# A change to a kernel

A Trainium2 kernel in raw Bass. Each change is traced through the code before it is run; then its result is given, and at the end why.

## The inputs

From the reference program:

~~~python
D_MODEL = 1024
BATCH = 1
SEQ = 512
DEPTH = 2
HEAD_DIM = 64
ROPE_THETA = 10000.0
NORM_EPS = 1e-6
BLOCK = 128
A_HEADS = 6
IDX_HEADS = 8
IDX_DIM = 64
TOPK_MAX = 256
B_GROUPS = ((128, 1), (512, 4), (2048, 16))
B_HEADS_PER_GROUP = 4
B_HEADS = B_HEADS_PER_GROUP * len(B_GROUPS)
C_HEADS = 8
C_KV_HEADS = 2
C_WINDOW = 128
N_BRANCHES = 3
D_FF = 4 * D_MODEL
IN_WIDTHS = (A_HEADS * HEAD_DIM, HEAD_DIM, HEAD_DIM,
             IDX_HEADS * IDX_DIM, IDX_DIM, IDX_HEADS,
             B_HEADS * HEAD_DIM, B_HEADS * HEAD_DIM, B_HEADS * HEAD_DIM,
             C_HEADS * HEAD_DIM, C_KV_HEADS * HEAD_DIM, C_KV_HEADS * HEAD_DIM,
             N_BRANCHES * D_MODEL)
IN_WIDTH = sum(IN_WIDTHS)
CTX_LEN = 256
GRID_W = 64
FOURIER_WIDTH = D_MODEL // 4
N_FOURIER_HEADS = 4
FOURIER_HEAD_DIM = FOURIER_WIDTH // N_FOURIER_HEADS
V_HEAD_DIM = 64
QK_NOPE_DIM = 64
QK_ROPE_DIM = 32
QK_HEAD_DIM = QK_NOPE_DIM + QK_ROPE_DIM
MLA_WIDTH = N_MLA_HEADS * V_HEAD_DIM
N_MOD = 6
def setup_inputs(seed=0):
    out = dict(first_inputs(seed))
    for name, value in second_inputs(seed + 1).items():
        if name != "x":
            out[name + "_2"] = value
    return out
def setup_inputs(seed=0):
    import zlib
    import numpy as np
    out = dict(_drawn_inputs(seed))
    spreads = {}
    factors = {'idx_k_norm': 3.43,
     'sinks': 8.0,
     'ctx_2': 3.958,
     'g_mix_2': 8.0,
     'b_fourier_2': 8.0,
     'g_q_a_2': 8.0,
     'g_kv_a_2': 8.0,
     'g_ffn_2': 6.681,
     'b_dw_2': 6.765,
     'g_final_2': 2.822}
    for name, (base, spread) in spreads.items():
        noise = np.random.default_rng([zlib.crc32(name.encode()), seed]).standard_normal(out[name].shape)
        drawn = base * np.exp(spread * noise) if base else spread * noise
        out[name] = __import__('jax').numpy.asarray(drawn.astype(out[name].dtype))
    for name, factor in factors.items():
        out[name] = (out[name] * factor).astype(out[name].dtype)
    return out
~~~

## The kernel

This version passes the check below. Parts that the changes do not touch are left out, as marked.

~~~python
from contextlib import ExitStack
import numpy as np
import concourse.bass as bass
from concourse import mybir
P = 128
F32 = mybir.dt.float32
F32R = mybir.dt.float32r
I32 = mybir.dt.int32
ACT = mybir.ActivationFunctionType
ALU = mybir.AluOpType
AX = mybir.AxisListType
D = 1024
KT = D // P
T = 512
QB = T // P
DEPTH = 2
HD = 64
# ... lines 18 to 22 left out
TWO_PI = 2.0 * np.pi
ROUND = 1.5 * 2.0 ** 23
A_HEADS, IDX_HEADS, B_HPG, C_HEADS = 6, 8, 4, 8
# ... lines 26 to 32 left out
COL_CK = COL_CQ + C_HEADS * HD
# ... lines 34 to 42 left out
IT_A = IT_IDX + (QB - 1) * IDX_HEADS
IT_B = IT_A + QB * A_HEADS
IT_C = IT_B + QB * B_HPG
ITEMS1 = IT_C + QB * C_HEADS
SX_A, SX_B, SX_C, SOFTS1 = 0, QB * A_HEADS, QB * (A_HEADS + B_HPG), QB * (A_HEADS + B_HPG + C_HEADS)
GROUPS1 = 3 * QB
NORMS1 = 2
# ... lines 50 to 55 left out
def shape_constants():
    q = np.arange(P)[:, None]
    s = np.arange(P)[None, :]
    ok = lambda m: np.where(m, 0.0, NEG).astype(np.float32)
    causal = ok(s <= q)
    free = np.zeros((P, 3 * P), np.float32)
# ... lines 62 to 65 left out
    masks = np.concatenate(parts, axis=1)
    half = HD // 2
    inv = (np.float32(10000.0) ** (-np.arange(half, dtype=np.float32) / np.float32(half))).astype(np.float32)
    inv = np.tile(inv, 4)[:, None]
# ... lines 70 to 76 stand in the diff
HG = 4
FQ, FKV = 384, 128
FF2 = 2816
SM = QH ** -0.5
# ... lines 81 to 86 left out
def tiles2(l):
# ... lines 88 to 90 left out
    for c, (_, pairs, _) in enumerate(FFN_CHUNKS):
# ... lines 92 to 104 left out
def win_steps(l):
# ... lines 106 to 108 left out
    for side, n, c0 in pieces(l, True):
        out.append(("norm", f"mix{l}{side}", KT, n, c0))
# ... lines 111 to 116 left out
    for side, n, c0 in pieces(l):
        out.append(("norm", f"q{l}{side}", 3, n, c0))
# ... lines 119 to 122 left out
    for side, n, c0 in pieces(l, True):
        out.append(("norm", f"kv{l}{side}", 1, n, c0))
# ... lines 125 to 137 left out
def norms2():
    k, n, out = (DEPTH * NORMS1 + 1) * KT, DEPTH * NORMS1 + 1, {}
# ... lines 140 to 165 left out
def shape_constants_2():
    n_freq = RH // 4
    inv = (np.float32(10000.0) ** (-np.arange(n_freq, dtype=np.float32) / np.float32(n_freq))).astype(np.float32)
    t = np.arange(T)
    rows, cols = (t // 64).astype(np.float32), (t % 64).astype(np.float32)
    ang = np.concatenate([rows[:, None] * inv, cols[:, None] * inv], axis=1).astype(np.float32)
    cos, sin = np.cos(ang.astype(np.float64)).T, np.sin(ang.astype(np.float64)).T
    table = np.zeros((P, T))
    table[64:96] = np.concatenate([cos, cos])
    table[96:128] = np.concatenate([-sin, sin])
    table = table.astype(np.float32)
    ropes = np.stack([table * np.float32(SM), table], axis=1)
    def dft(n, reps=1):
        a = 2.0 * np.pi * ((np.arange(n)[:, None] * np.arange(n)[None, :]) % n) / n
# ... lines 180 to 182 left out
    chan = np.concatenate([two(c64), two(s64)], axis=1).astype(np.float32)
    pos = []
    for n in (T, TC):
        c, s_ = dft(n)
        scale = 1.0 / np.sqrt(n * 64.0)
        both = np.stack([c * scale, -s_ * scale], axis=1)
        pos.append(both.reshape(n // P, P, 2, n).transpose(1, 0, 2, 3).reshape(P, -1).astype(np.float32))
    return {"c_ropes": ropes.reshape(P, 2 * T), "c_dft": np.concatenate([chan, *pos], axis=1)}
class Names:
    pass
def place(nc, at, name, shape, dt=F32):
    return nc.alloc_sbuf_tensor_at(name, shape, dt, offset=at), (at + 4 * int(np.prod(shape[1:])) + 31) // 32 * 32
def slab_of(c, l=0, per_layer=0, i=0, step=0):
    return l * per_layer + c + i * step, c % 2, l * (per_layer // 2) + c // 2 + i * (step // 2)
def two_stacks(nc, io, out):
    m, s = Names(), Names()
    with ExitStack() as ctx:
        at = 16512
        m.hT, at = place(nc, at, "hT", [P, KT, T])
        m.wst, at = place(nc, at, "wst", [P, 2, SLAB])
        m.whi, at = place(nc, at, "whi", [P, 2, SLAB], F32R)
# ... lines 204 to 213 stand in the diff
        m.sinT, at = place(nc, at, "sinT", [P, T])
        m.masks, at = place(nc, at, "masks", [P, MASKS])
        a_area = at
        m.AQ, at = place(nc, at, "AQ", [P, 3, T])
        m.AK, at = place(nc, at, "AK", [P, T])
        m.IQ, at = place(nc, at, "IQ", [P, 4, T])
        m.IK, at = place(nc, at, "IK", [P, T])
        m.VA, at = place(nc, at, "VA", [P, QB, HD])
        m.IW, at = place(nc, at, "IW", [P, QB, IDX_HEADS])
        m.CQ, at = place(nc, at, "CQ", [P, 4, T])
        m.CK, at = place(nc, at, "CK", [P, T])
        m.VC, at = place(nc, at, "VC", [P, QB, 2 * HD])
        ma_area = at
        m.MA, at = place(nc, at, "MA", [P, 1152])
        m.ikraw, _ = place(nc, ma_area, "ikraw", [P, T])
        m.iknorm, _ = place(nc, ma_area + 2048, "iknorm", [P, T])
        m.OB, _ = place(nc, ma_area, "OB", [P, QB, 4 * HD])
        m.OC, _ = place(nc, a_area, "OC", [P, QB, 8 * HD])
        m.OA, _ = place(nc, a_area + 8192, "OA", [P, QB, 6 * HD])
        m.mh, _ = place(nc, a_area, "mh", [P, KT, T], F32R)
        m.ml, _ = place(nc, a_area + 16384, "ml", [P, KT, T], F32R)
        b_area = at
        assert a_area + 32768 <= b_area
        m.BQK, at = place(nc, at, "BQK", [P, 12, T])
        m.VB, at = place(nc, at, "VB", [P, QB, 12 * HD])
        m.oh, _ = place(nc, b_area, "oh", [P, 9, T], F32R)
        m.ol, _ = place(nc, b_area + 18432, "ol", [P, 9, T], F32R)
# ... lines 241 to 256 stand in the diff
        m.rows, _ = place(nc, work + 4096, "rows", [P, 2, 256])
        m.sg, _ = place(nc, work, "sg", [P, 6, T])
        m.mt, _ = place(nc, work + 12288, "mt", [P, 2, T])
        m.mtmp, _ = place(nc, work + 16384, "mtmp", [P, T])
        m.ur, _ = place(nc, work, "ur", [P, 2, T])
        m.us, _ = place(nc, work + 4096, "us", [P, 2, T])
        m.of, _ = place(nc, work + 8192, "of", [P, 2, T])
        m.sq, _ = place(nc, work + 10368, "sq", [P, 2, T])
        m.vT, _ = place(nc, work + 10368, "vT", [P, 2, T])
        m.cosR, _ = place(nc, work + 14464, "cosR", [P, T])
        m.sinR, _ = place(nc, work + 16512, "sinR", [P, T])
        m.rik, _ = place(nc, work + 18560, "rik", [P, T])
        m.posi, _ = place(nc, work, "posi", [P, T], I32)
# ... lines 270 to 275 stand in the diff
        m.sm2, at = place(nc, at, "sm2", [P, SMALL2])
        m.mod, at = place(nc, at, "mod", [P, 6, KT, 2])
        m.G, at = place(nc, at, "G", [P, 2, KT, 2])
        m.ropes, at = place(nc, at, "ropes", [P, 2, T])
        base2 = at
        m.fT, at = place(nc, at, "fT", [P, 2, TA])
        o_area = at
        m.O2, at = place(nc, at, "O2", [P, 6, KH * VH])
        m.cqr, _ = place(nc, o_area, "cqr", [P, 3, TA])
        m.ckvr, _ = place(nc, o_area + 9216, "ckvr", [P, TA])
        m.krr, _ = place(nc, o_area + 12288, "krr", [P, 2, TA])
        m.f2h, _ = place(nc, o_area, "f2h", [P, 2, TA], F32R)
        m.f2l, _ = place(nc, o_area + 6144, "f2l", [P, 2, TA], F32R)
        c_area = at
        m.cqh, at = place(nc, at, "cqh", [P, 3, TA], F32R)
        m.cql, at = place(nc, at, "cql", [P, 3, TA], F32R)
        m.ckvh, at = place(nc, at, "ckvh", [P, TA], F32R)
        m.ckvl, at = place(nc, at, "ckvl", [P, TA], F32R)
        m.dft, _ = place(nc, c_area, "dft", [P, 2 * P + QB * 2 * T + 2 * 2 * TC])
        w2_area = at
        m.P2, at = place(nc, at, "P2", [P, 2, TA])
        m.PT2, at = place(nc, at, "PT2", [P, 2, TA])
        m.qs2, at = place(nc, at, "qs2", [P, 2, P])
        m.rt, at = place(nc, at, "rt", [P, 2, T])
        m.den2, at = place(nc, at, "den2", [P, 2, HG])
        m.rden2, at = place(nc, at, "rden2", [P, HG])
        m.nmax2, at = place(nc, at, "nmax2", [P, 2])
        assert at <= 229344, at
        m.AB, _ = place(nc, w2_area, "AB", [P, QB, 2, 2 * P])
        m.f2, _ = place(nc, w2_area + 8192, "f2", [P, 2, T])
        x_area = 16512 + 4 * (KT * T + 6 * SLAB)
        m.Q4, _ = place(nc, x_area, "Q4", [P, HG, TA])
        m.K4, _ = place(nc, x_area + 12288, "K4", [P, HG, TA])
        m.V4, _ = place(nc, x_area + 24576, "V4", [P, 6, HG * VH])
        m.gh, at = place(nc, base2, "gh", [P, KT, TA], F32R)
        m.gl, at = place(nc, at, "gl", [P, KT, TA], F32R)
        m.cg, at = place(nc, at, "cg", [P, T])
        m.cv, at = place(nc, at, "cv", [P, T])
        m.sgl, at = place(nc, at, "sgl", [P, T])
        m.gu, at = place(nc, at, "gu", [P, T])
        m.ot2, at = place(nc, at, "ot2", [P, 2, T])
        assert at <= 229344, at
        n_area = w2_area
        m.sq2, _ = place(nc, n_area, "sq2", [P, 2, T])
        m.sum2, _ = place(nc, n_area + 12288, "sum2", [P, TA])
        m.xn2, _ = place(nc, n_area + 4096, "xn2", [P, 2, T])
        m.rstd2, _ = place(nc, n_area + 8192, "rstd2", [P, T])
        psum = ctx.enter_context(nc.psum_tensor("psum", [P, 8 * 512], F32))
        ps = [psum[:, 512 * b:512 * (b + 1)] for b in range(8)]
        ident, ones = m.cst[:, 0:P], m.cst[:, P:2 * P]
        inv, sign = m.cst[:, 256:257], m.cst[:, 257:258]
        def sem(name):
            return ctx.enter_context(nc.semaphore(name))
        s.consts_in, s.pos_in = sem("consts_in"), sem("pos_in")
# ... lines 330 to 334 left out
        s.swap_ready, s.rope_done = sem("swap_ready"), sem("rope_done")
# ... lines 336 to 350 left out
        s.o_ready = sem("o_ready")
        s.ot_done, s.of_ready = sem("ot_done"), sem("of_ready")
        s.oh_ready, s.ol_ready = sem("oh_ready"), sem("ol_ready")
# ... lines 354 to 362 stand in the diff
        s.r_ready, s.r_used = sem("r_ready"), sem("r_used")
        s.h_squared = sem("h_squared")
        s.sm2_in, s.ctx_in = sem("sm2_in"), sem("ctx_in")
# ... lines 366 to 390 left out
        @block.sync
        def _(sp):
            sp.dma_start(m.sm1[:, :], io["small_1"]).then_inc(s.gain_in, 16)
# ... lines 394 to 402 stand in the diff
                    sp.wait_ge(s.hi_ready, 2 * i + slot + 1)
                    sp.wait_ge(s.lo_ready, 2 * i + slot + 1)
                    sp.dma_start(m.wst[:, slot, :],
                                 io["weights"][bass.ds(2 * i + slot, 1)].rearrange("a p n -> p (a n)")
                                 ).then_inc(s.loaded[slot], 16)
            sp.wait_ge(s.final_ready, 1)
            sp.dma_start(out, m.hT[:, :, :]).then_inc(s.out_done, 16)
            sp.wait_ge(s.out_done, 16)
        @block.gpsimd
        def _(pool):
            def stage(item, parity, g, tile_ap, row0, qb):
                if g == 0:
                    pool.wait_ge(s.s_done, item + 1)
                return nc.gpsimd.tensor_copy(
                    m.qs[row0:row0 + HD, parity, g, :],
# ... lines 418 to 423 stand in the diff
                item0 = l * ITEMS1
                hold(pool, s.rope_done, l * ROPES1 + ROPES1 + 2)
                for qb in range(1, QB):
                    with pool.Fori(0, IDX_HEADS // 2) as i:
                        for par in range(2):
                            item = item0 + IT_IDX + (qb - 1) * IDX_HEADS + 2 * i + par
                            stage(item, par, 0, pick(m.IQ, i), par * HD, qb).then_inc(s.q_staged, 1)
                for qb in range(QB):
                    with pool.Fori(0, A_HEADS // 2) as i:
                        for par in range(2):
                            item = item0 + IT_A + qb * A_HEADS + 2 * i + par
                            stage(item, par, 0, pick(m.AQ, i), par * HD, qb).then_inc(s.q_staged, 1)
                for qb in range(QB):
                    with pool.Fori(0, B_HPG // 2) as i:
                        for par in range(2):
                            item = item0 + IT_B + qb * B_HPG + 2 * i + par
                            for g in range(3):
                                last = stage(item, par, g, pick(m.BQK, 2 * g + i), par * HD, qb)
                            last.then_inc(s.q_staged, 1)
                for qb in range(QB):
                    with pool.Fori(0, C_HEADS // 2) as i:
                        for par in range(2):
                            item = item0 + IT_C + qb * C_HEADS + 2 * i + par
                            stage(item, par, 0, pick(m.CQ, i), par * HD, qb).then_inc(s.q_staged, 1)
            for l in range(DEPTH):
                with pool.Fori(0, 3) as hg:
                    hold(pool, s.acc_free, tiles2(l)["hg"] - FREE_OFF + (24 if l == 0 else 20) * (hg + 1) + 4)
                    for n, (qb, j, side) in enumerate(items2(l)):
# ... lines 452 to 456 left out
        def _(pe):
# ... lines 458 to 460 left out
            def columns_tile(bank, slot, kts, col, rh, rl, k0=0, late=()):
                for n, k in enumerate(kts):
# ... lines 463 to 482 left out
            def norm_sums(norm):
                hold(pe, s.sq_ready, (norm + 1) * KT)
                pe.matmul(ps[4][:, :], ones, m.sq[:, 1, :], start=True, stop=True).then_inc(s.sq_used, KT)
            class Group:
                def __init__(self, branch, qb, l):
                    first_item, first_soft, heads = ((IT_A, SX_A, A_HEADS), (IT_B, SX_B, B_HPG),
                                                     (IT_C, SX_C, C_HEADS))[branch]
# ... lines 490 to 502 left out
                def turn(self, i, par):
# ... lines 504 to 509 left out
                    for b, c in enumerate(blocks):
                        last = pe.transpose(ps[bank + b // 4][:, (b % 4) * P:(b % 4 + 1) * P],
                                            m.S[:, par, c:c + P], ident)
                    last.then_inc(s.t_done, 1)
                def weighted(self, i, par):
# ... lines 515 to 519 left out
                    for b, v in enumerate(vs):
# ... lines 521 to 551 left out
            for l in range(DEPTH):
# ... lines 553 to 557 left out
                v = FR_A
                for sl in range(5):
                    slab_split(slab0 + SL_A + sl)
                    for t in range(1 if sl == 4 else 2):
# ... lines 562 to 568 stand in the diff
                        v += 1
                bank_free(v)
                hold(pe, s.vt_ready, 2 * l + 1)
                for j in range(2):
                    for b in range(QB):
                        c = (QB * j + b) * HD
                        last = pe.transpose(ps[v % 4][:, c:c + HD], m.vT[HD:P, j, b * P:(b + 1) * P],
                                            m.cst[HD:P, HD:P])
# ... lines 577 to 585 left out
                pe.matmul(ps[4][0:HD, :], m.cst[0:HD, P:P + HD], m.iknorm[0:HD, :], start=True, stop=True
                          ).then_inc(s.ik_stat, 1)
                pe.wait_ge(s.rstd_ready, l + 1)
                for b in range(QB):
                    last = pe.matmul(ps[5][:, b:b + 1], m.rstd[:, b * P:(b + 1) * P], m.cst[:, 0:1],
# ... lines 591 to 615 left out
                for b in range(QB):
                    last = pe.transpose(ps[v % 4][:, b * P:(b + 1) * P], m.vT[:, 0, b * P:(b + 1) * P], ident)
# ... lines 618 to 625 left out
                            pe.wait_ge(s.r_ready, l * IT_A + IT_IDX + (qb - 1) * IDX_HEADS + 2 * i + par + 1)
                            n = (qb + 1) * P
                            pe.matmul(ps[par][:, 0:n], m.qs[:, par, 0, :], m.IK[:, 0:n], start=True, stop=True
                                      ).then_inc(s.s_done, 1)
# ... lines 630 to 643 stand in the diff
                rows_of(0, 0)
                with pe.Fori(0, ADA_SLABS // 2 - 1) as i:
                    rows_of(i, 1)
# ... lines 647 to 655 left out
                for n, g in enumerate(groups):
# ... lines 657 to 680 left out
                for j in range(9):
                    src, c = (m.OA, j) if j < 3 else (m.OB, j - 3) if j < 5 else (m.OC, j - 5)
                    pe.wait_ge(s.of_ready, l * 9 + j + 1)
                    for b in range(QB):
                        last = pe.transpose(ps[4 + j % 2][:, b * P:(b + 1) * P], src[:, b, c * P:(c + 1) * P], ident)
                    last.then_inc(s.ot_done, 1)
                hold(pe, s.of_ready, (l + 1) * 9 + 2)
                with pe.Fori(0, 2) as jp:
                    for half in range(2):
# ... lines 690 to 699 left out
                        for b, (kts, k0) in enumerate((((0, 1, 2), 0), ((3, 4), 0), ((0, 1, 2, 3), 5))):
# ... lines 701 to 716 left out
                def up(q, i):
                    for sl in range(2):
                        slab_split(slab0 + SL_MLP + 8 * q + 2 * i + sl)
                        for t in range(2):
                            first = isinstance(q, int) and q == i == sl == t == 0
                            late = [(k, s.x_ready, (l * NORMS1 + 1) * KT + k + 1) for k in range(KT)] if first else ()
# ... lines 723 to 725 left out
                            if first:
                                norm_sums(l * NORMS1 + 1)
# ... lines 728 to 763 left out
            def sums2(name, kt, n):
                k0 = NORMS2[name][0]
                if summed(name):
                    c0 = T if name[-1] == "1" else 0
                    pe.wait_ge(s.sq_ready, k0 + kt)
                    pe.matmul(ps[4][:, 0:n], ones, m.sum2[:, c0:c0 + n], start=True, stop=True).then_inc(s.sq_used, kt)
# ... lines 770 to 780 left out
            for l in range(DEPTH):
# ... lines 782 to 923 left out
                for c, (_, pairs, first) in enumerate(FFN_CHUNKS):
# ... lines 925 to 955 left out
        def _(act):
            def split(slab, slot, turn, tiles):
# ... lines 958 to 960 left out
                act.activation(m.whi[:, slot, :], m.wst[:, slot, :], ACT.Copy).then_inc(s.hi_ready, 1)
            def swap_halves(rope, tile_count, src, rows=P):
# ... lines 963 to 965 left out
                for a in range(0, rows, 64):
                    act.activation(m.xs[a:a + 32, rope[1], :], src[a + 32:a + 64, :], ACT.Copy)
                    last = act.activation(m.xs[a + 32:a + 64, rope[1], :], src[a:a + 32, :], ACT.Copy)
                last.then_inc(s.swap_ready, 1)
            def norm(n):
                act.wait_ge(s.var_ready, n + 1)
                act.activation(m.rstd[:, :], m.rstd[:, :], ACT.Sqrt).then_inc(s.std_ready, 1)
            def head(k, gain):
                act.activation(m.xh[:, k, :], m.hT[:, k, :], ACT.Copy, scale=m.sm1[:, gain + k:gain + k + 1]
                               ).then_inc(s.xh_ready, 1)
            def exponentials(group, i, par):
# ... lines 977 to 980 left out
                act.activation(m.S[:, par, 0:width], m.S[:, par, 0:width], ACT.Exp, bias=m.nmax[:, par:par + 1],
                               scale=-1.0, accum_out=m.den[:, (branch * QB + qb) % 2, bass.ds(col, 1)]
                               ).then_inc(s.exp_ready, 1)
            def copies(group, i, par):
# ... lines 985 to 990 left out
                for b in range(0, nb, 4):
                    w = min(4, nb - b) * P
                    last = act.activation(m.PT[:, par, b * P:b * P + w], ps[bank + b // 4][:, 0:w], ACT.Copy)
                last.then_inc(s.t_copied, 1)
            def soft_of(branch, qb):
# ... lines 996 to 1000 left out
                return SX_C + qb * C_HEADS, near + 1, near // P
# ... lines 1002 to 1012 left out
                if k % 2 == 0:
                    act.wait_ge(s.h_in[k // 2], 16)
                head(k, 0)
# ... lines 1016 to 1022 stand in the diff
            act.wait_ge(s.angles, 2)
            act.activation(m.sinT[:, :], m.ang[:, :], ACT.Sin).then_inc(s.tables, 1)
            for l in range(DEPTH):
# ... lines 1026 to 1037 stand in the diff
                        for t in range(2):
                            j = 2 * sl + t
                            swap_halves((rope0 + RP_B + 4 * i + j, (RP_B + j) % 2), tile0 + TL_B + 4 * i + j + 1,
                                        ps[(FR_B + j) % 4])
                        next_split(SL_B + sl, TL_B + 2 * sl + 2 + 4 * i, i, 2)
                act.wait_ge(s.ik_var, l + 1)
                act.activation(m.rik[0:HD, :], m.rik[0:HD, :], ACT.Sqrt).then_inc(s.ik_std, 1)
# ... lines 1045 to 1054 left out
                for qb in range(1, QB):
                    with act.Fori(0, IDX_HEADS // 2) as i:
                        for par in range(2):
# ... lines 1058 to 1061 left out
                            act.activation(m.R[:, par, 0:n], ps[par][:, 0:n], ACT.Relu, scale=float(HD ** -0.5)
                                           ).then_inc(s.r_ready, 1)
                with act.Fori(0, ADA_SLABS // 2) as i:
                    for slot in range(2):
# ... lines 1066 to 1072 stand in the diff
                group_l = lambda soft: l * SOFTS1 + soft
                groups = [(branch, qb) for branch in range(3) for qb in range(QB)]
                pairs_of = lambda group: (A_HEADS, B_HPG, C_HEADS)[group[0]] // 2
                for n, g in enumerate(groups):
# ... lines 1077 to 1088 left out
                for j in range(9):
                    act.wait_ge(s.ot_done, l * 9 + j + 1)
                    act.wait_ge(s.ol_ready, l * 9 + j - 1) if j >= 2 else None
                    act.activation(m.of[:, j % 2, :], ps[4 + j % 2][:, :], ACT.Copy).then_inc(s.of_ready, 1)
                    act.drain()
                    act.activation(m.oh[:, j, :], m.of[:, j % 2, :], ACT.Copy).then_inc(s.oh_ready, 1)
                with act.Fori(0, 2) as jp:
                    for half in range(2):
# ... lines 1097 to 1106 left out
                        for t in range(2):
                            act.wait_ge(s.mt_ready, l * 8 + 4 * jp + 2 * half + t + 2)
                            act.activation(m.mh[:, bass.ds(4 * jp + 2 * half + t, 1), :].rearrange("p a n -> p (a n)"),
                                           m.mt[:, t, :], ACT.Copy).then_inc(s.mh_ready, 1)
# ... lines 1111 to 1116 left out
                norm(l * NORMS1 + 1)
# ... lines 1118 to 1134 left out
            norm(DEPTH * NORMS1)
# ... lines 1136 to 1139 left out
            def heads2(name, kt, n, dst, shift=None):
                k0 = NORMS2[name][0]
                for k in range(kt):
                    act.wait_ge(s.xn_ready, k0 + k + 1 - X_OFF)
                    src = m.xn2[:, (k0 + k) % 2, 0:n]
                    if shift is None:
                        ins = act.activation(dst(k), src, ACT.Copy)
                    else:
                        ins = act.activation(dst(k), src, ACT.Identity, bias=shift(k))
# ... lines 1149 to 1151 left out
            act.wait_ge(s.sq_ready, (DEPTH * NORMS1 + 1) * KT)
            act.dma_start(m.sm2[:, :], io["small_2"]).then_inc(s.sm2_in, 16)
            act.dma_start(m.cT[:, :, :], io["ctx_t"]).then_inc(s.ctx_in, 16)
            act.dma_start(m.ropes[:, :, :].rearrange("p a n -> p (a n)"), io["c_ropes"]).then_inc(s.ctx_in, 16)
# ... lines 1156 to 1159 left out
            for l in range(DEPTH):
# ... lines 1161 to 1218 left out
                act.dma_start(m.dft[:, :], io["c_dft"]).then_inc(s.dft_in, 16)
                n = 12 * l
                for j in range(6):
                    for side, w, _ in lat_con:
# ... lines 1223 to 1225 left out
                        act.activation(m.ot2[:, n % 2, 0:w], ps[6 + n % 2][:, 0:w], ACT.Copy).then_inc(s.ot2_copied, 1)
                        act.drain()
                        act.activation(x_dst(side)(2 + j), m.ot2[:, n % 2, 0:w], ACT.Copy).then_inc(s.oth_ready, 1)
                        n += 1
                n, f = (0, 0) if l == 0 else (12, 4)
                for side, w, c0 in lat_con:
# ... lines 1232 to 1237 left out
                    for c in range(2):
# ... lines 1239 to 1241 left out
                        act.activation(m.f2[:, c, 0:w], ps[6 + c][:, 0:w], ACT.Copy).then_inc(s.f2_copied, 1)
                        act.drain()
                        act.activation(m.f2h[:, c, c0:c0 + w], m.f2[:, c, 0:w], ACT.Copy).then_inc(s.f2h_ready, 1)
# ... lines 1245 to 1259 left out
                for c, (pair0, pairs, first) in enumerate(FFN_CHUNKS):
                    with act.Fori(0, pairs // 2) as i:
                        for sl in range(2):
                            for side, n, c0 in lat_con:
# ... lines 1264 to 1279 left out
                                act.activation(m.sgl[:, 0:n], m.cg[:, 0:n], ACT.Silu).then_inc(s.silu_ready, 1)
                                hold(act, s.gu_ready, at + 2)
                                act.activation(m.gh[:, bass.ds(u, 1), c0:c0 + n].rearrange("p a n -> p (a n)"),
                                               m.gu[:, 0:n], ACT.Copy).then_inc(s.gh_ready, 1)
# ... lines 1284 to 1288 left out
        def _(dve):
            STT, TT, TS = nc.vector.scalar_tensor_tensor, nc.vector.tensor_tensor, nc.vector.tensor_scalar
            def split(slab, slot):
                dve.wait_ge(s.hi_ready, slab + 3)
                TT(m.wlo[:, slot, :], m.wst[:, slot, :], m.whi[:, slot, :].bitcast(F32), ALU.subtract
                   ).then_inc(s.lo_ready, 1)
            def rotate(rope, src, dests, cos, sin, rows=P, frees=None):
                dve.drain()
                dve.wait_ge(s.swap_ready, rope[0] + 1)
                xs = m.xs[0:rows, rope[1], :]
                ins = TT(m.xc[0:rows, :], src[0:rows, :], cos[0:rows, :], ALU.mult)
                if frees:
                    ins.then_inc(s.acc_free, frees)
                TT(xs, xs, sin[0:rows, :], ALU.mult)
                dve.drain()
                for r0, r1, dst in dests:
                    ins = TT(dst, m.xc[r0:r1, :], m.xs[r0:r1, rope[1], :], ALU.add)
# ... lines 1306 to 1308 left out
            def squares(h):
                dve.drain()
                TT(m.sq[:, 0, :], h, h, ALU.mult)
                dve.drain()
                TT(m.sq[:, 1, :], m.sq[:, 1, :], m.sq[:, 0, :], ALU.add)
            def stats(n, split_between=None):
# ... lines 1315 to 1318 left out
                TS(m.rstd[:, :], ps[4][:, :], 1.0 / D, EPS, ALU.mult, ALU.add).then_inc(s.var_ready, 1)
# ... lines 1320 to 1322 left out
            def tail(n, k, gain):
                dve.wait_ge(s.xh_ready, n * KT + k + 1)
                STT(m.xl[:, k, :], m.hT[:, k, :], m.sm1[:, gain + k:gain + k + 1], m.xh[:, k, :].bitcast(F32),
                    ALU.mult, ALU.subtract).then_inc(s.x_ready, 1)
            def attention(item0, soft0, pairs, segs, width, parts, normalize_before, sink=None):
                def item(i, par):
# ... lines 1329 to 1331 left out
                    nmax = m.nmax[:, par:par + 1]
                    hold(dve, s.s_done, item0 + 2 * i + par + 3)
                    if sink is not None:
                        least = m.S[:, par, width - 1:width]
                        nc.vector.tensor_copy(least, sink(par, i))
                        dve.drain()
                    for bank, c0, w, mask in segs(par):
                        ins = nc.vector.tensor_tensor_reduce(
                            m.S[:, par, c0:c0 + w], ps[bank][:, 0:w], mask, -(HD ** -0.5), least, ALU.add, ALU.min,
                            nmax)
                        least = nmax
# ... lines 1343 to 1353 left out
                normalize_before()
                with dve.Fori(1, pairs) as i:
                    for par in range(2):
# ... lines 1357 to 1362 stand in the diff
                   ps[6 + group % 2][:, 0:heads * HD].rearrange("p (h d) -> p h d", d=HD),
                   m.rden[:, 0:heads].unsqueeze(2).broadcast_to([P, heads, HD]), ALU.mult).then_inc(s.o_ready, 1)
                dve.drain()
# ... lines 1366 to 1376 left out
            dve.sem_inc(s.xn_ready, DEPTH * NORMS1 * KT)
            split(0, 0)
            dve.wait_ge(s.gain_in, 16)
            for k in range(KT):
# ... lines 1381 to 1412 stand in the diff
                TT(m.BQK[:, 0:half, :], m.BQK[:, 0:half, :], m.BQK[:, half:2 * half, :], ALU.add)
                dve.drain()
                half //= 2
            TT(m.sq[:, 1, :], m.BQK[:, 0, :], m.BQK[:, 1, :], ALU.add)
            dve.wait_ge(s.tables, 2)
            TS(m.sinT[:, :], m.sinT[:, :], sign, None, ALU.mult)
            dve.drain()
            for l in range(DEPTH):
                slab0, tile0, rope0 = l * SLABS1, l * TILES1, l * ROPES1
                stats(l * NORMS1)
                TT(m.cosR[:, :], m.cosT[:, :], m.rstd[:, :], ALU.mult)
                TT(m.sinR[:, :], m.sinT[:, :], m.rstd[:, :], ALU.mult).then_inc(s.rstd_ready, 1)
# ... lines 1425 to 1429 left out
                for sl in range(5):
                    if sl < 4:
                        for t in range(2):
                            tile = r
                            src = ps[(FR_A + tile) % 4]
                            if tile < 3:
                                dst = whole(m.AQ[:, tile, :])
                            elif tile == 3:
                                dst = [(0, HD, m.AK[0:HD, :]), (0, HD, m.AK[HD:P, :])]
                            else:
                                dst = whole(m.IQ[:, tile - 4, :])
                            if tile == 3:
                                dve.wait_ge(s.swap_ready, rope0 + r + 1)
                                TT(m.vT[HD:P, 0, :], src[HD:P, :], m.rstd[HD:P, :], ALU.mult)
                            rotate((rope0 + r, r % 2), src, dst, m.cosR, m.sinR, frees=1)
                            r += 1
                    if sl == 4:
                        dve.wait_ge(s.acc_ready, tile0 + 9)
                        TT(m.vT[HD:P, 1, :], ps[(FR_A + 8) % 4][HD:P, :], m.rstd[HD:P, :], ALU.mult
# ... lines 1449 to 1456 left out
                        TS(m.IW[:, :, :], turned[:, 1, :, 0:IDX_HEADS], float(np.float32(IDX_HEADS ** -0.5)), None,
                           ALU.mult).then_inc(s.acc_free, 8)
                    next_split(SL_A + sl)
                with dve.Fori(0, 3) as i:
                    for sl in range(2):
                        for t in range(2):
                            j = 2 * sl + t
                            rotate((rope0 + RP_B + 4 * i + j, (RP_B + j) % 2), ps[(FR_B + j) % 4],
                                   whole(col(m.BQK, 4 * i + j)), m.cosR, m.sinR, frees=1)
                        next_split(SL_B + sl, i, 2)
                dve.wait_ge(s.ik_stat, l + 1)
                TS(m.rik[0:HD, :], ps[4][0:HD, :], 1.0 / HD, EPS, ALU.mult, ALU.add).then_inc(s.ik_var, 1)
                dve.wait_ge(s.ik_std, l + 1)
                nc.vector.reciprocal(m.rik[0:HD, :], m.rik[0:HD, :])
                dve.drain()
                STT(m.iknorm[0:HD, :], m.ikraw[0:HD, :], m.sm1[0:HD, 40 + l:41 + l], m.rik[0:HD, :],
# ... lines 1473 to 1478 left out
                for sl in range(3):
                    for b in range(QB):
                        t = 4 * sl + b
                        dve.wait_ge(s.acc_ready, tile0 + TL_BV + t + 1)
                        TS(m.VB[:, b, sl * 256:(sl + 1) * 256], ps[(FR_BV + t) % 4][:, 0:256], m.rtok[:, b:b + 1], None,
                           ALU.mult).then_inc(s.acc_free, 1)
                    next_split(SL_BV + sl)
                for t in range(4):
                    r = RP_C + t
                    rotate((rope0 + r, r % 2), ps[(FR_C + t) % 4], whole(m.CQ[:, t, :]), m.cosR, m.sinR, frees=1)
                    if t % 2:
                        next_split(SL_C + t // 2)
                rotate((rope0 + RP_C + 4, (RP_C + 4) % 2), ps[(FR_C + 4) % 4], whole(m.CK[:, :]), m.cosR, m.sinR, frees=1)
                dve.wait_ge(s.acc_ready, tile0 + TL_C + 6)
                TT(m.vT[:, 0, :], ps[(FR_C + 5) % 4][:, :], m.rstd[:, :], ALU.mult).then_inc(s.vt_ready, 1)
# ... lines 1494 to 1500 left out
                for qb in range(1, QB):
# ... lines 1502 to 1504 left out
                    with dve.Fori(0, IDX_HEADS // 2) as i:
                        for par in range(2):
                            dve.drain()
                            dve.wait_ge(s.r_ready, l * IT_A + IT_IDX + (qb - 1) * IDX_HEADS + 2 * i + par + 3)
                            STT(acc, m.R[:, par, 0:n], m.IW[:, qb, bass.ds(2 * i + par, 1)], acc,
                                ALU.mult, ALU.add).then_inc(s.r_used, 1)
# ... lines 1511 to 1526 left out
                for branch in range(3):
                    for qb in range(QB):
# ... lines 1529 to 1531 left out
                        it0, sx0, heads, dst = ((IT_A, SX_A, A_HEADS, m.OA), (IT_B, SX_B, B_HPG, m.OB),
# ... lines 1533 to 1591 left out
                for sl in range(4):
                    for t in range(2):
                        j = 2 * sl + t
                        dve.wait_ge(s.acc_ready, tile0 + TL_WO + j + 1)
                        TT(m.hT[:, j, :], m.hT[:, j, :], ps[(FR_WO + j) % 4][:, :], ALU.add).then_inc(s.acc_free, 1)
# ... lines 1597 to 1602 left out
                for q in range(4):
# ... lines 1604 to 1621 left out
                    for sl in range(4):
                        for t in range(2):
# ... lines 1624 to 1626 left out
                            TT(h, h, ps[(FR_MLP + j) % 4][:, :], ALU.add).then_inc(s.acc_free, 1)
# ... lines 1628 to 1638 left out
            def norm2(name, kt, n, src, gain, shift=None, dst=None, width=D):
# ... lines 1640 to 1650 left out
                TS(m.rstd2[:, 0:n], ps[4][:, 0:n], 1.0 / width, EPS, ALU.mult, ALU.add).then_inc(s.var_ready, 1)
# ... lines 1652 to 1654 left out
                def normed(k):
                    xn = m.xn2[:, (k0 + k) % 2, 0:n]
                    STT(xn, src(k), gain(k), m.rstd2[:, 0:n], ALU.mult, ALU.mult).then_inc(s.xn_ready, 1)
# ... lines 1658 to 1682 left out
            for l in range(DEPTH):
# ... lines 1684 to 1711 left out
                for step in win_steps(l):
# ... lines 1713 to 1730 left out
                    elif step[0] == "tile":
# ... lines 1732 to 1734 left out
                        if c < 6:
                            dst = m.cqr[:, c, c0:c0 + n] if c < 3 else (
                                m.ckvr[:, c0:c0 + n] if c == 3 else m.fT[:, c - 4, c0:c0 + n])
                            nc.vector.tensor_copy(dst, bank[:, 0:n]).then_inc(s.acc_free, 1)
# ... lines 1739 to 1750 left out
                with dve.Fori(0, 3) as hg:
                    tile = tl["hg"]
                    for j in range(HG):
                        for side, n, c0 in lat_con:
# ... lines 1755 to 1765 left out
                            else:
                                TS(m.Q4[0:QH, j, T:TA], bank[0:QH, 0:n], SM, None, ALU.mult).then_inc(s.acc_free, 1)
# ... lines 1768 to 1840 left out
                def gated_residual(t, gate, col, side, n, with_squares):
                    h, g = residual(side)(col), m.mod[:, gate, col, side:side + 1]
                    STT(h, ps[t % 4][:, 0:n], g, h, ALU.mult, ALU.add).then_inc(s.acc_free, 1)
# ... lines 1844 to 1939 left out
def _stream_2(w_in, w_fourier, w_q_b, w_kv_b, w_out, w_up, w_down):
    slabs = []
    for l in range(DEPTH):
# ... lines 1943 to 1958 left out
        for pair0, pairs, _ in FFN_CHUNKS:
# ... lines 1960 to 1962 left out
            rows = w_down[l][pair0 * P:(pair0 + pairs) * P]
# ... lines 1964 to 1975 left out
def kernel(**inputs):
# ... lines 1977 to 1990 left out
    io = {}
    for name, v in arrays.items():
        io[name] = nc.dram_tensor(name, v.shape, mybir.dt.from_np(v.dtype), kind="ExternalInput").ap()
# ... lines 1994 to 1997 left out
~~~

## The check

Each version is built for the chip and then run in the instruction-level simulator with its race detector on. The run must end, and the outputs must be finite and agree with the reference within bounds. A version can fail by a data race, a semaphore race, a deadlock, NaN or inf, wrong values, a read of memory that it has not written, or a refusal by the build. The simulator fills memory that was never written with NaN and refuses most reads of bytes that still belong to an earlier tile.

## Change 1, to the kernel above

~~~diff
--- before.py
+++ after.py
@@ -70,7 +70,9 @@
     sign = np.where((np.arange(P) // half) % 2 == 0, -1.0, 1.0).astype(np.float32)[:, None]
     ident = np.eye(P, dtype=np.float32)
     ones = np.ones((P, P), np.float32)
-    return {"c_masks": masks, "c_ident": np.concatenate([ident, ones, inv, sign], axis=1)}
+    pick = np.zeros((P, 2), np.float32)
+    pick[0::32, 0] = pick[1::32, 1] = 1.0
+    return {"c_masks": masks, "c_ident": np.concatenate([ident, ones, inv, sign, pick], axis=1)}
 TC = 256
 TA = T + TC
 KH, QH, RH, VH = 12, 96, 32, 64
@@ -204,10 +206,9 @@
         m.wlo, at = place(nc, at, "wlo", [P, 2, SLAB], F32R)
         m.xh, at = place(nc, at, "xh", [P, KT, T], F32R)
         m.xl, at = place(nc, at, "xl", [P, KT, T], F32R)
-        m.cst, at = place(nc, at, "cst", [P, 258])
+        m.cst, at = place(nc, at, "cst", [P, 260])
         m.sm1, at = place(nc, at, "sm1", [P, 74])
-        m.nsink, at = place(nc, at, "nsink", [P, 2 * C_HEADS])
-        m.cs, at = place(nc, at, "cs", [P, KT, 2])
+        m.nsink, m.rden, m.nmax = m.sm1[:, 42:58], m.sm1[:, 58:70], m.sm1[:, 70:72]
         m.mods, at = place(nc, at, "mods", [P, DEPTH, 6 * KT * 2])
         region = at
         m.cosT, at = place(nc, region, "cosT", [P, T])
@@ -241,16 +242,15 @@
         m.uh, _ = place(nc, b_area, "uh", [P, KT, T], F32R)
         m.ul, _ = place(nc, b_area + 16384, "ul", [P, KT, T], F32R)
         work = at
-        m.S, at = place(nc, at, "S", [P, 2, 1296])
+        m.S, at = place(nc, at, "S", [P, 2, 1280])
         m.PT, at = place(nc, at, "PT", [P, 2, 1280])
         m.qs, at = place(nc, at, "qs", [P, 2, 3, P])
         m.den, at = place(nc, at, "den", [P, 2, 12])
-        m.rden, at = place(nc, at, "rden", [P, 12])
-        m.nmax, at = place(nc, at, "nmax", [P, 2])
         m.top8, at = place(nc, at, "top8", [P, 8])
+        m.cs, at = place(nc, at, "cs", [P, KT, 32])
         m.rstd, at = place(nc, at, "rstd", [P, T])
         m.rtok, at = place(nc, at, "rtok", [P, QB])
-        assert at <= 229344, at
+        assert at <= 229376, at
         m.xs, _ = place(nc, work, "xs", [P, 2, T])
         m.xc, _ = place(nc, work + 4096, "xc", [P, T])
         m.R, _ = place(nc, work, "R", [P, 2, T])
@@ -270,6 +270,7 @@
         m.ang, _ = place(nc, work + 2048, "ang", [P, T])
         m.turns, _ = place(nc, work + 4096, "turns", [P, T])
         m.red, _ = place(nc, work + 6144, "red", [P, T])
+        m.part, _ = place(nc, work + 8192, "part", [P, T])
         m.cT, at = place(nc, region, "cT", [P, KT, TC])
         m.xch, at = place(nc, at, "xch", [P, KT, TC], F32R)
         m.xcl, at = place(nc, at, "xcl", [P, KT, TC], F32R)
@@ -354,9 +355,9 @@
         s.mt_ready, s.mh_ready, s.m_ready = sem("mt_ready"), sem("mh_ready"), sem("m_ready")
         s.relu_ready = sem("relu_ready")
         s.uh_ready = sem("uh_ready")
-        s.angles, s.tables = sem("angles"), sem("tables")
+        s.ang_raw, s.angles, s.tables = sem("ang_raw"), sem("angles"), sem("tables")
         s.ada_turned, s.row_copied = sem("ada_turned"), sem("row_copied")
-        s.cs_ready, s.ada_used = sem("cs_ready"), sem("ada_used")
+        s.cs_clear, s.cs_ready, s.ada_used = sem("cs_clear"), sem("cs_ready"), sem("ada_used")
         s.vt_ready = sem("vt_ready")
         s.part_free = sem("part_free")
         s.masks_in = sem("masks_in")
@@ -394,9 +395,10 @@
             sp.dma_start(m.wst[:, 0, :], io["weights"][0]).then_inc(s.loaded[0], 16)
             for k in range(0, KT, 2):
                 sp.dma_start(m.hT[:, k:k + 2, :], io["x_t"][:, k:k + 2, :]).then_inc(s.h_in[k // 2], 16)
+                if k == 0:
+                    sp.dma_start(m.posi[:, :], io["pos"]).then_inc(s.pos_in, 16)
+                    sp.dma_start(m.cst[:, :], io["c_ident"]).then_inc(s.consts_in, 16)
             sp.dma_start(m.wst[:, 1, :], io["weights"][1]).then_inc(s.loaded[1], 16)
-            sp.dma_start(m.cst[:, :], io["c_ident"]).then_inc(s.consts_in, 16)
-            sp.dma_start(m.posi[:, :], io["pos"]).then_inc(s.pos_in, 16)
             sp.dma_start(m.masks[:, :], io["c_masks"]).then_inc(s.masks_in, 16)
             with sp.Fori(1, SLABS_ALL // 2) as i:
                 for slot in range(2):
@@ -418,6 +420,27 @@
                     tile_ap[row0:row0 + HD, qb * P:(qb + 1) * P])
             def pick(buf, i):
                 return buf[:, bass.ds(i, 1), :].rearrange("p a n -> p (a n)")
+            nc.gpsimd.memset(m.cs[:, :, :], 0.0).then_inc(s.cs_clear, 1)
+            c1 = 6.28125
+            c2 = float(np.float32(np.round((TWO_PI - c1) * 2 ** 19) / 2 ** 19))
+            c3 = float(np.float32(TWO_PI - c1 - c2))
+            pool.wait_ge(s.ang_raw, 1)
+            for which, dst in ((0, m.red), (1, m.ang)):
+                scalars = nc.gpsimd.tensor_scalar
+                pool.drain()
+                scalars(m.turns[:, :], m.ang[:, :], 1.0 / TWO_PI, 0.25 if which == 0 else 0.0, ALU.mult, ALU.add)
+                pool.drain()
+                scalars(m.turns[:, :], m.turns[:, :], ROUND, -ROUND, ALU.add, ALU.add)
+                for n, c in enumerate((c1, c2, c3)):
+                    pool.drain()
+                    scalars(m.part[:, :], m.turns[:, :], -c, None, ALU.mult)
+                    pool.drain()
+                    nc.gpsimd.tensor_tensor(dst[:, :], m.part[:, :], (m.ang if n == 0 else dst)[:, :], ALU.add)
+                pool.drain()
+                if which == 0:
+                    scalars(dst[:, :], dst[:, :], float(np.pi / 2), None, ALU.add)
+                    pool.drain()
+                scalars(dst[:, :], dst[:, :], 3.1415925, -3.1415925, ALU.min, ALU.max).then_inc(s.angles, 1)
             nc.gpsimd.memset(m.qs[:, :, :, :], 0.0)
             pool.drain()
             for l in range(DEPTH):
@@ -562,7 +585,7 @@
                         bank_free(v)
                         late = [(k, s.x_ready, l * NORMS1 * KT + k + 1) for k in range(KT)] if v == FR_A else ()
                         done(columns_tile(v % 4, (SL_A + sl) % 2, range(KT), t * P, m.xh, m.xl, late=late))
-                        if v == (3 if l == 0 else 0):
+                        if v == (2 if l == 0 else 0):
                             if l == 0:
                                 pe.wait_ge(s.consts_in, 16)
                             norm_sums(l * NORMS1)
@@ -630,14 +653,15 @@
                 def rows_of(i, slot):
                     pe.wait_ge(s.loaded[slot], 16 * ((l * SLABS1 + SL_ADA) // 2 + i + 1))
                     for k in range(KT):
-                        last = pe.matmul(ps[5 + slot][0:2, 0:256], m.cs[:, k, :], m.wst[:, slot, k * 256:(k + 1) * 256],
-                                         start=k == 0, stop=k == KT - 1)
+                        rows = slice(32 * (k % 4), 32 * (k % 4) + 32)
+                        last = pe.matmul(ps[5 + slot][rows, 0:256], m.cs[:, k, :],
+                                         m.wst[:, slot, k * 256:(k + 1) * 256], start=k < 4, stop=k >= 4)
                     last.then_inc(s.ada_used, 1)
                 def columns_of(i, slot):
                     pe.wait_ge(s.row_copied, l * ADA_SLABS + 2 * i + slot + 1)
                     for t in range(2):
                         last = pe.matmul(ps[7][:, bass.ds(8 * i + 4 * slot + 2 * t, 2)],
-                                         m.rows[0:2, slot, t * P:(t + 1) * P], m.cst[0:2, 0:2], start=True, stop=True)
+                                         m.rows[:, slot, t * P:(t + 1) * P], m.cst[:, 258:260], start=True, stop=True)
                     last.then_inc(s.ada_turned, 1)
                 pe.wait_ge(s.cs_ready, 1)
                 hold(pe, s.gate_free, l * 24 + 4)
@@ -1016,7 +1040,8 @@
             split(1, 1, 0, None)
             for k in range(KT):
                 act.activation(m.BQK[:, k, :], m.hT[:, k, :], ACT.Square).then_inc(s.h_squared, 1)
-            act.activation(m.cs[:, :, :], m.sm1[:, 58:74].rearrange("p (k s) -> p k s", s=2), ACT.Silu
+            act.wait_ge(s.cs_clear, 1)
+            act.activation(m.cs[:, :, 0:2], m.sm1[:, 58:74].rearrange("p (k s) -> p k s", s=2), ACT.Silu
                            ).then_inc(s.cs_ready, 1)
             act.wait_ge(s.angles, 1)
             act.activation(m.cosT[:, :], m.red[:, :], ACT.Sin).then_inc(s.tables, 1)
@@ -1026,12 +1051,13 @@
                 tile0, rope0, free0 = l * TILES1, l * ROPES1, l * FREES1
                 def next_split(c, tiles, i=0, step=0):
                     split(*slab_of(c + 2, l, SLABS1, i, step), tile0 + tiles)
-                norm(l * NORMS1)
                 r = RP_A
                 for sl, tiles, count in ((0, (0, 1), 2), (1, (2, 3), 4), (2, (4, 5), 6), (3, (6, 7), 8), (4, (), 9)):
                     for t in tiles:
                         swap_halves((rope0 + r, r % 2), tile0 + t + 1, ps[(FR_A + t) % 4])
                         r += 1
+                    if sl == 0:
+                        norm(l * NORMS1)
                     next_split(SL_A + sl, count)
                 with act.Fori(0, 3) as i:
                     for sl in range(2):
@@ -1066,7 +1092,7 @@
                         act.wait_ge(s.ada_used, l * ADA_SLABS + 2 * i + slot + 1)
                         act.sem_inc(s.hi_ready, 1)
                         act.sem_inc(s.lo_ready, 1)
-                        act.activation(m.rows[0:2, slot, :], ps[5 + slot][0:2, 0:256], ACT.Copy
+                        act.activation(m.rows[:, slot, :], ps[5 + slot][:, 0:256], ACT.Copy
                                        ).then_inc(s.row_copied, 1)
                 for sl in range(2):
                     split(*slab_of(SL_MERGE + sl, l, SLABS1), tile0 + TL_C + 9)
@@ -1357,6 +1383,7 @@
                         item(i, par)
             def normalize(group, soft_end, heads, dst):
                 dve.wait_ge(s.pv_done, soft_end + 2)
+                dve.drain()
                 nc.vector.reciprocal(m.rden[:, 0:heads], m.den[:, group % 2, 0:heads])
                 dve.drain()
                 TT(dst.rearrange("p (h d) -> p h d", d=HD),
@@ -1381,32 +1408,14 @@
                 if k % 2 == 0:
                     dve.wait_ge(s.h_in[k // 2], 16)
                 tail(0, k, 0)
+                if k == 1:
+                    dve.wait_ge(s.pos_in, 16)
+                    nc.vector.tensor_copy(m.ang[:, :], m.posi[:, :])
+                    dve.drain()
+                    dve.wait_ge(s.consts_in, 16)
+                    TS(m.ang[:, :], m.ang[:, :], inv, None, ALU.mult).then_inc(s.ang_raw, 1)
             split(1, 1)
-            dve.wait_ge(s.pos_in, 16)
-            dve.wait_ge(s.consts_in, 16)
-            c1 = 6.28125
-            c2 = float(np.float32(np.round((TWO_PI - c1) * 2 ** 19) / 2 ** 19))
-            c3 = float(np.float32(TWO_PI - c1 - c2))
-            nc.vector.tensor_copy(m.ang[:, :], m.posi[:, :])
-            dve.drain()
-            TS(m.ang[:, :], m.ang[:, :], inv, None, ALU.mult)
-            for which, dst in ((0, m.red), (1, m.ang)):
-                dve.drain()
-                TS(m.turns[:, :], m.ang[:, :], 1.0 / TWO_PI, 0.25 if which == 0 else 0.0, ALU.mult, ALU.add)
-                dve.drain()
-                TS(m.turns[:, :], m.turns[:, :], ROUND, -ROUND, ALU.add, ALU.add)
-                dve.drain()
-                STT(dst[:, :], m.turns[:, :], -c1, m.ang[:, :], ALU.mult, ALU.add)
-                dve.drain()
-                STT(dst[:, :], m.turns[:, :], -c2, dst[:, :], ALU.mult, ALU.add)
-                dve.drain()
-                STT(dst[:, :], m.turns[:, :], -c3, dst[:, :], ALU.mult, ALU.add)
-                dve.drain()
-                if which == 0:
-                    TS(dst[:, :], dst[:, :], float(np.pi / 2), None, ALU.add)
-                    dve.drain()
-                TS(dst[:, :], dst[:, :], 3.1415925, -3.1415925, ALU.min, ALU.max).then_inc(s.angles, 1)
-            TS(m.nsink[:, :], m.sm1[:, 42:58], -1.0, None, ALU.mult)
+            TS(m.nsink, m.nsink, -1.0, None, ALU.mult)
             dve.wait_ge(s.h_squared, KT)
             half = KT // 2
             while half > 1:
~~~

### Trace

1. Hunks in order.
- `shape_constants`: `c_ident` gains two `pick` columns, giving 260.
- Placement: `cst` is 260 wide. `nsink`, `rden`, `nmax` become views of `sm1` columns 42:58, 58:70, 70:72. The early `cs` goes.
- Work area: `S` shrinks from 1296 to 1280 per parity, `rden` and `nmax` go, `cs` becomes [P, KT, 32], and the assert rises to 229376.
- New alias `part` at `work + 8192`.
- New semaphores `ang_raw` and `cs_clear`.
- sync: the `posi` and `cst` DMAs move earlier.
- gpsimd: a `cs` memset and the angle reduction come before the `qs` memset.
- tensor: layer 0's `norm_sums` moves to v == 2. Ada rows use four quadrants of banks 5 and 6, and columns contract over 128 partitions into bank 7.
- scalar: waits `cs_clear`, Silu into `cs[:, :, 0:2]`, `norm` after the first two swaps, `rows` copied whole.
- vector: a drain in `normalize`, angles started at k == 1, `nsink` negated in place.

2. Space, within 5 KiB of the limit. The ada code slices `wst` at `k * 256` up to 2048, so SLAB is taken as 2048.
- From 16512: `hT` 16384, three slab buffers 49152, `xh` and `xl` 32768, giving 114816.
- `cst` is 1040 bytes, padded to 1056; `sm1` takes 320 and `mods` 768, so `region` = 116960.
- `cosT` and `sinT` give 121056. The buffers from `AQ` to `VC` take 31872, `MA` 4608, `BQK` and `VB` 36864.
- Work: `S` 10240, `PT` 10240, `qs` 3072, `den` 96, `top8` 32, `cs` 1024, `rstd` 2048, `rtok` 32, in all 26784.
- The total is 221184 + 4·MASKS. MASKS is left out. At 2048 columns the total is 229376, exactly the new limit and the 224 KiB that the Trainium skill's SBUF page gives per partition. Nothing printed exceeds it.

3. `pick` and the quadrants. Partition 32q holds stream 0 of the partial sum of k = q and k = q+4, and partition 32q+1 holds stream 1. Each quadrant gets `start` at k = 0..3 and accumulates at k = 4..7. By the skill's PSUM page a start clears bits in the quadrants written only, so k = 1 leaves quadrant 0 alone. `pick[0::32, 0]` and `pick[1::32, 1]` sum the four parts. The remaining `cs` columns are zero, because `cs_clear` precedes Silu and `pe.wait_ge(s.cs_ready, 1)` precedes the matmuls. All 128 rows of the bank are therefore finite and written in columns 0:256, before the copy reads them. The math closes.

4. Do the views in `sm1` collide with Silu's read of 58:74? `nmax` and `rden` are written in `attention` and `normalize`. The first item waits `s_done` from score matmuls that follow PE's wait on `cs_ready`, and ACT raises that at Silu's completion. The negation touches 42:58 only. Closed, also for `normalize`, where the new drain stands before `reciprocal` and another follows it.

5. Angles. DVE writes `ang` after `pos_in` and `consts_in`, then raises `ang_raw` to 1, and Pool waits for 1. Pool drains between dependent operations. For `which` = 0 it writes `red` and leaves `ang`. For `which` = 1, n = 0 reads `ang` and writes `ang`, and n = 1, 2 go on from it, after `turns` was taken from the old value. ACT waits `angles` 1 for `red` and 2 for `ang`. `part` spans work+8192 to work+10240 and `sq` starts at +10368, so they are disjoint. No PSUM operand is on Pool. Closed.

6. The moved norm: can it deadlock? In layer 0 PE reaches v = 2 with banks 0, 1, 2 and both initial slabs split, then issues `norm_sums(0)`. ACT swaps tiles 0 and 1 into `xs` slots 0 and 1, needing only those tiles, then waits `var_ready`. DVE's `stats` comes before its first `rotate`. ACT waits for nothing that needs slab 2 before that point. In layer 1 the `late` waits on `x_ready` hold the first tile until the tails after the MLP, so the swap does not overwrite live work data. No cycle.

7. The smaller `S` moves its neighbours. Which fixed offsets assumed 1296? Before, `S` ended at 2·1296·4 = 10368, `PT` at 20608, and `qs` began at +20608. The unchanged line `m.rik, _ = place(nc, work + 18560, "rik", [P, T])` spans 18560 to 20608, ending exactly at the old `qs`. Now `PT` ends at 20480 and `qs` begins there. `rik` and `qs` share bytes 20480 to 20608: `rik` columns 480..511 and `qs[:, 0, 0, 0:32]`.

8. Are values lost? `rik` uses rows 0:HD only. Parity 0 staging rewrites rows 0..63 of `qs` before each use, and the zero rows 64..127 stay untouched by `rik`. Staging in layer l starts after `hold(pool, s.rope_done, l * ROPES1 + ROPES1 + 2)`. That waits for the layer's rotations, among them the C rotations, which follow DVE's last printed use of `rik`. So staging against `rik` is ordered in the same layer.

9. Is the initial memset ordered too? Pool issues `nc.gpsimd.memset(m.qs[:, :, :, :], 0.0)` after its last `angles` increment, with no increment of its own. DVE writes `TS(m.rik[0:HD, :], ps[4][0:HD, :], ...)` after `dve.wait_ge(s.ik_stat, l + 1)`; ACT then rewrites it with Sqrt and DVE with reciprocal.
- Memset before `rik`: DVE knows of Pool through `tables` 2, hence `angles` 2, raised before the memset. Pool's next increment comes behind layer 0's `rope_done` wait, which comes after `rik`. No signal from Pool can carry the memset's completion to the `rik` write.
- `rik` before memset: Pool's only waits so far are `ang_raw` 1 and drains, and `ang_raw` is raised before slab 1 is even subtracted.
Neither direction has an edge. Pool's `drain` orders Pool alone, and the skill says the engines meet only through semaphores. The two writes to partitions 0..63, bytes 20480..20607, are unordered whatever the timing. The old layout had them disjoint.

10. Remaining places. `cosR` at 14464..16512 and `sinR` at 16512..18560 stay inside `PT`. `sq` and `vT` now start 128 bytes inside `PT`, with no Pool memset there. The new `cs`, at 23680..24704, lies past every printed alias of the first stack's work area, the furthest being `rik`.

11. Weighing. The arithmetic, the semaphore counts, and the space sum under the assumed MASKS close. The `qs` memset against layer 0's `rik` writes is the one fault found. It holds on every schedule, though the memset will probably finish long before in time, so values would likely be right. A detector that asks for ordering should report it in layer 0's index-key normalisation. The forecast is a data race.

Verdict before the run: it fails with a data race (chance of passing: 7 in 100).

### Result

The version failed with a data race.

~~~text
RaceCondition: Single-core race (core 0)
WRITE(xs_92) without proper synchronization with prior op READ(ang_108) which is Activation instruction #21, but this WRITE is only synchronized with Activation instructions through #9.
Prior Instruction I-14691 : ACT Activation wait:S[angles]>=2 out=[dt.float32@sinT_59_set:[[512, 128], [1, 512]]] in=[dt.float32@ang_108_set:[[512, 128], [1, 512]], 0, 1, 0] func=ActivationFunctionType.Sin  update:S[tables]++1
Current Instruction I-14700 : ACT Activation wait:S[rope_done]>=2 out=[dt.float32@xs_92_set+512:[[1024, 32], [1, 512]]] in=[dt.float32@psum_set+131584:[[4096, 32], [1, 512]], 0, 1, 0] func=ActivationFunctionType.Copy 
~~~

## Trying a fix

The prior operation is ACT's Sin, which reads `ang` after `angles` 2; the current one is ACT's copy into `xs`+512, slot 1, from `psum`+131584, partition 32 of bank 1: tile 1's swap. Both occupy work+2048..4096. Moving `norm(l * NORMS1)` below two swaps set this off. Its `var_ready` wait formerly followed DVE's `tables` 2 and covered Sin; now the copy's `rope_done` 2 covers ACT only through #9. The repair needs Sin's completion before `xs`; a drain after Sin supplies it and keeps the later norm. Step 9's separate `rik`/`qs` overlap still stands: `S` lost 128 bytes, but the fixed offsets stayed. Moving `sq`, `vT`, `cosR`, `sinR` and `rik` down 128 restores their old places against `S`, `PT` and `qs`.

~~~diff
--- before.py
+++ after.py
@@ -262,9 +262,9 @@
         m.us, _ = place(nc, work + 4096, "us", [P, 2, T])
         m.of, _ = place(nc, work + 8192, "of", [P, 2, T])
-        m.sq, _ = place(nc, work + 10368, "sq", [P, 2, T])
-        m.vT, _ = place(nc, work + 10368, "vT", [P, 2, T])
-        m.cosR, _ = place(nc, work + 14464, "cosR", [P, T])
-        m.sinR, _ = place(nc, work + 16512, "sinR", [P, T])
-        m.rik, _ = place(nc, work + 18560, "rik", [P, T])
+        m.sq, _ = place(nc, work + 10240, "sq", [P, 2, T])
+        m.vT, _ = place(nc, work + 10240, "vT", [P, 2, T])
+        m.cosR, _ = place(nc, work + 14336, "cosR", [P, T])
+        m.sinR, _ = place(nc, work + 16384, "sinR", [P, T])
+        m.rik, _ = place(nc, work + 18432, "rik", [P, T])
         m.posi, _ = place(nc, work, "posi", [P, T], I32)
         m.ang, _ = place(nc, work + 2048, "ang", [P, T])
@@ -1048,4 +1048,5 @@
             act.wait_ge(s.angles, 2)
             act.activation(m.sinT[:, :], m.ang[:, :], ACT.Sin).then_inc(s.tables, 1)
+            act.drain()
             for l in range(DEPTH):
                 tile0, rope0, free0 = l * TILES1, l * ROPES1, l * FREES1
~~~

The drain finishes Sin's read before any `xs` write and waits for no other engine, so no count changes and no cycle arises. The shifted buffers end at 20480, where `qs` begins; `sq` starts where `part` and `S` end. No new pair of aliases overlaps and the space total stays. The remaining risk is another ordering in left-out lines, which the first race hid, especially around the moved norm or the `sm1` views. A pass is more likely than not. Chance of passing: 76 in 100.

The patched version passed the check.

The run confirms that the two hunks together pass; neither was tested alone, so step 9's overlap was never reported, and the patched version was not run on a chip. The shifts move neither `xs` nor `ang`, so the drain is the hunk that cures the reported race. It orders more than that race needs: tile 0's copy into slot 0 now also waits for Sin, though only slot 1 shares bytes with `ang`. The later `norm` stays. The message's #9 is the bound for the copy as a whole, not for `rope_done` 2 alone as the try puts it; the lines of `swap_halves` that would show its waits are left out.

## Why change 1 failed

The rule that decides the case comes from the message: for the check, queue order alone does not order one ScalarE activation's write after an earlier activation's read of the same bytes. Before the change, the path through DVE and back, by way of `norm`, protected these lines. The effect on a chip was not tested. The Trainium skill calls the ScalarE queue strict FIFO, so harm from a write after a read looks unlikely, but this is unproven.

The trace in hindsight. The forecast class came true by a wrong cause: the trace blamed `rik` against the `qs` memset. Step 6 was false in "needing only those tiles": the slot 1 swap also needs the second Sin to have read `ang`. For layer 0 it tested the moved `norm` only for deadlock; it considered overwritten work data for layer 1 alone. Step 5 closed `ang` without its alias `xs`. Step 11's "in layer 0's index-key normalisation" missed; the report came at the first tile swaps. The 128-byte overlap recounts correctly. That second race is likely real, but no run reported it. In the patched version `rik` ends at 18432 + 2048 = 20480, where `qs` begins, so the memset's place no longer matters to it. Step 2 guessed MASKS; the passing build confirms that the space fits, not the 2048 columns.

To carry over. When a wait such as the one inside `norm` is moved later on an engine, list the buffers and aliases touched by the instructions that now come before it. Check that another path still orders them after the conflicting earlier accesses that the wait covered, the engine's own included. A check for deadlock does not show this.
